# A change to a kernel

A Trainium2 kernel in Tile. Each change is traced through the code before it is run; then its result is given, and at the end why.

## The inputs

From the reference program:

~~~python
D_MODEL = 1024
BATCH = 1
SEQ = 2048
DEPTH = 1
MIX_WIDTH = D_MODEL
ATTN_WIDTH = MIX_WIDTH // 2
LRU_WIDTH = MIX_WIDTH - ATTN_WIDTH
HEAD_DIM = 64
N_ATTN_HEADS = ATTN_WIDTH // HEAD_DIM
LRU_BLOCK = 64
N_LRU_BLOCKS = LRU_WIDTH // LRU_BLOCK
CONV_WIDTH = 4
LRU_C = 8.0
ROPE_THETA = 500000.0
ROPE_DIMS = HEAD_DIM // 4
DILATED_PATTERNS = ((128, 1), (512, 4), (2048, 16))
D_FF = 4 * D_MODEL
IN_COLS = 3 * ATTN_WIDTH + 2 * LRU_WIDTH
EPS = 1e-6
NEG = -1e30
kernel_name = "hybrid_rglru_dilated_attn_adaln_block"
_drawn_inputs = setup_inputs
def setup_inputs(seed: int = 0) -> dict:
    key = jax.random.key(seed)
    ks = jax.random.split(key, 24)
    f32 = jnp.float32
    def nrm(k, shape, scale):
        return jax.random.normal(k, shape, f32) * scale
    x = nrm(ks[0], (BATCH, SEQ, D_MODEL), 1.0)
    c = nrm(ks[1], (BATCH, D_MODEL), 1.0)
    offsets = jax.random.randint(ks[2], (BATCH, 1), 0, 1024, dtype=jnp.int32)
    positions = (offsets + jnp.arange(SEQ, dtype=jnp.int32)[None, :]).astype(jnp.int32)
    w_ada = nrm(ks[3], (DEPTH, D_MODEL, 6 * D_MODEL), 0.5 * D_MODEL ** -0.5)
    b_ada = nrm(ks[4], (DEPTH, 6 * D_MODEL), 0.02)
    norm1_g = 1.0 + nrm(ks[5], (DEPTH, D_MODEL), 0.02)
    w_in = nrm(ks[6], (DEPTH, D_MODEL, IN_COLS), D_MODEL ** -0.5)
    conv_w = nrm(ks[7], (DEPTH, CONV_WIDTH, LRU_WIDTH), CONV_WIDTH ** -0.5)
    conv_b = nrm(ks[8], (DEPTH, LRU_WIDTH), 0.02)
    lru_wa = nrm(ks[9], (DEPTH, 2, N_LRU_BLOCKS, LRU_BLOCK, LRU_BLOCK), LRU_BLOCK ** -0.5)
    lru_ba = nrm(ks[10], (DEPTH, 2, LRU_WIDTH), 0.02)
    lru_wx = nrm(ks[11], (DEPTH, 2, N_LRU_BLOCKS, LRU_BLOCK, LRU_BLOCK), LRU_BLOCK ** -0.5)
    lru_bx = nrm(ks[12], (DEPTH, 2, LRU_WIDTH), 0.02)
    u = jax.random.uniform(ks[13], (DEPTH, 2, LRU_WIDTH), f32, 0.9, 0.999)
    a0 = u ** (1.0 / LRU_C)
    lru_lam = jnp.log(a0) - jnp.log1p(-a0)
    attn_out_g = 1.0 + nrm(ks[14], (DEPTH, ATTN_WIDTH), 0.02)
    lru_out_g = 1.0 + nrm(ks[15], (DEPTH, LRU_WIDTH), 0.02)
    w_out = nrm(ks[16], (DEPTH, MIX_WIDTH, D_MODEL), MIX_WIDTH ** -0.5)
    norm2_g = 1.0 + nrm(ks[17], (DEPTH, D_MODEL), 0.02)
    w_ff1 = nrm(ks[18], (DEPTH, D_MODEL, D_FF), D_MODEL ** -0.5)
    w_ff2 = nrm(ks[19], (DEPTH, D_FF, D_MODEL), D_FF ** -0.5)
    final_g = 1.0 + nrm(ks[20], (D_MODEL,), 0.02)
    return {"x": x, "c": c, "positions": positions, "w_ada": w_ada, "b_ada": b_ada,
            "norm1_g": norm1_g, "w_in": w_in, "conv_w": conv_w, "conv_b": conv_b,
            "lru_wa": lru_wa, "lru_ba": lru_ba, "lru_wx": lru_wx, "lru_bx": lru_bx,
            "lru_lam": lru_lam, "attn_out_g": attn_out_g, "lru_out_g": lru_out_g,
            "w_out": w_out, "norm2_g": norm2_g, "w_ff1": w_ff1, "w_ff2": w_ff2,
            "final_g": final_g}
def setup_inputs(seed=0):
    import zlib
    import numpy as np
    out = dict(_drawn_inputs(seed))
    spreads = {}
    factors = {'norm1_g': 8.0,
     'conv_b': 4.441,
     'lru_ba': 45.1,
     'lru_bx': 39.175,
     'attn_out_g': 122.305,
     'lru_out_g': 122.836,
     'norm2_g': 18.597,
     'final_g': 27.966}
    for name, (base, spread) in spreads.items():
        noise = np.random.default_rng([zlib.crc32(name.encode()), seed]).standard_normal(out[name].shape)
        drawn = base * np.exp(spread * noise) if base else spread * noise
        out[name] = __import__('jax').numpy.asarray(drawn.astype(out[name].dtype))
    for name, factor in factors.items():
        out[name] = (out[name] * factor).astype(out[name].dtype)
    return out
~~~

## The kernel

This version passes the check below. Parts that the changes do not touch are left out, as marked.

~~~python
from contextlib import ExitStack, contextmanager
import numpy as np
import concourse.bass as bass
import concourse.tile as tile
from concourse import mybir
from concourse._compat import with_exitstack
F32 = mybir.dt.float32
F32R = mybir.dt.float32r
BF16 = mybir.dt.bfloat16
I32 = mybir.dt.int32
AF = mybir.ActivationFunctionType
ALU = mybir.AluOpType
AX = mybir.AxisListType
P = 128
S = 2048
D = 1024
NT = S // P
NH = 8
HD = 64
DFF = 4096
# ... lines 21 to 44 left out
def block_kernel(ctx: ExitStack, tc, x, vecs, pos, w_ada, b_ada, fg, w_in, lwa, lwx, w_out, w1, w2, cst, out):
    nc = tc.nc
    V, G, A, T, SY = nc.vector, nc.gpsimd, nc.scalar, nc.tensor, nc.sync
    cp = ctx.enter_context(tc.tile_pool(name="cp", bufs=1))
    sx = ctx.enter_context(tc.tile_pool(name="sx", bufs=1))
    stage = ExitStack()
    sb = [stage.enter_context(tc.tile_pool(name="sb", bufs=1))]
    ps = ctx.enter_context(tc.tile_pool(name="ps", bufs=1, space=bass.MemoryType.PSUM))
    dr = ctx.enter_context(tc.tile_pool(name="dr", bufs=1, space=bass.MemoryType.DRAM))
    BUFS = {"hT": 8, "L8": 6, "wh": 4, "r4": 4, "st": 6, "t2": 8, "bc": 2}
    PBUFS = {"mm": 3, "tr": 2, "g": 3}
    cnt = [0]
    def sbt(tag, shape, dt=F32):
        cnt[0] += 1
        return (sx if tag in ("L8", "st") else sb[0]).tile(list(shape), dt, tag=tag, name=f"{tag}_{cnt[0]}", bufs=BUFS[tag])
    def pst(tag, shape=(P, 512), dt=F32):
        cnt[0] += 1
        return ps.tile(list(shape), dt, tag=tag, name=f"p{tag}_{cnt[0]}", bufs=PBUFS[tag])
    def drt(name, shape, dt=F32):
        return dr.tile(list(shape), dt, tag=name, name=name)
    def cpt(name, shape, dt=F32):
        return cp.tile(list(shape), dt, tag=name, name=name)
    def f(ap):
        return ap.bitcast(F32)
    def mm(o, l, r, st, sp):
        T.matmul(o, l, r, start=st, stop=sp, skip_group_check=True)
    def rnd(eng, o, i):
        if eng is A:
            A.activation(o, i, AF.Copy)
        elif eng is V:
            V.tensor_copy(o, i)
        else:
            G.tensor_scalar(o, i, 1.0, None, ALU.mult)
    ck = cpt("ck", (P, C_KEEP))
    SY.dma_start(ck, cst[:, 0:C_KEEP])
    vr = sbt("t2", (P, P))
    G.memset(vr, 0.0)
    SY.dma_start(vr[0:V_ROWS], vecs)
    ident = ck[:, C_ID:C_ID + P]
    perm = ck[:, C_PM:C_PM + P]
    identb = cpt("identb", (P, P), BF16)
    mb1 = cpt("mb1", (P, 256), BF16)
    mb2 = cpt("mb2", (P, 256), BF16)
    ones = cpt("ones", (P, P))
    V.memset(ones, 1.0)
    junk = cpt("junk", (P, 1024), BF16)
    pc = pst("tr")
    T.transpose(pc[:, 0:P], vr, ident)
    vc = cpt("vc", (P, P))
    V.tensor_copy(vc, pc[:, 0:P])
    sc = cpt("sc", (P, 8))
    A.activation(sc, vc[:, V_C:V_C + 8], AF.Tanh, scale=0.5)
    V.scalar_tensor_tensor(sc, sc, 1.0, vc[:, V_C:V_C + 8], ALU.add, ALU.mult)
    V.tensor_scalar(sc, sc, 0.5, None, ALU.mult)
    Dbc = [drt(f"Dbc{i}", (P, D)) for i in range(2)]
    Dxr = [drt(f"Dxr{j}", (P, S + 8)) for j in range(4)]
    Dh = [[drt(f"Dh{g}_{i}", (P, S)) for i in range(4)] for g in range(2)]
    Dcs = drt("Dcs", (P, 2, 2, 512))
    Dq = [[drt(f"D{n}{i}", (NH, HD, S)) for i in range(2)] for n in "qk"]
    Dv = drt("Dv", (NH, S, HD))
    Dg = [drt(f"Dg{j}", (P, S)) for j in range(4)]
    Drec = [drt(f"Drec{i}", (4, P, S)) for i in range(2)]
    Dat = [drt(f"Dat{i}", (4, P, S)) for i in range(2)]
# ... lines 108 to 114 stand in the diff
    onr = sbt("L8", (2, S))
    G.memset(onr, 1.0)
    hooks = []
    def later(fn, k=1):
        hooks.append([k, fn])
    def tick():
        for h in hooks:
            h[0] -= 1
        due = [h for h in hooks if h[0] <= 0]
        hooks[:] = [h for h in hooks if h[0] > 0]
        for _, fn in due:
            fn()
    side = []
    def step(n=1):
        tick()
        for _ in range(n):
            side[:] = [g for g in side if run(g, 1)]
    def flush():
        while hooks or side:
            step()
    def run(g, n=10 ** 9):
        for _ in range(n):
            if next(g, "end") == "end":
                return False
        return True
    def ada(v, tag):
        acc = sbt(tag, (P, D))
        nxt = None
        for k in range(5):
            t, nxt = nxt, None
            if k < 4:
                nxt = sbt("L8", (P, 2, D))
                SY.dma_start(nxt, w_ada[256 * k:256 * (k + 1), v * D:(v + 1) * D].rearrange("(k p) c -> p k c", p=P))
            if t is not None:
# ... lines 149 to 157 left out
    def ada_cols(v, acc, dst, g_col=None):
        pc = pst("tr")
# ... lines 160 to 164 left out
        if g_col is not None:
            V.scalar_tensor_tensor(dst, dst, 1.0, vc[:, g_col:g_col + 8], ALU.add, ALU.mult)
    def ada_rows(v, acc, i):
        br = sbt("t2", (1, 512)), sbt("t2", (1, 512))
        for hf in range(2):
            SY.dma_start(br[hf], b_ada[v:v + 1, hf * 512:(hf + 1) * 512])
        for hf in range(2):
            s = slice(hf * 512, (hf + 1) * 512)
            p_ = pst("g")
            T.matmul(p_, ones, acc[:, s], start=True, stop=False, skip_group_check=True)
            T.matmul(p_, ones[0:1, :], br[hf], start=False, stop=True, skip_group_check=True)
            t = sbt("st", (P, 512))
            A.activation(t, p_, AF.Copy)
            SY.dma_start(Dbc[i][:, s], t)
    gs1, sh1, gs2, sh2 = (cpt(n, (P, 8)) for n in ("gs1", "sh1", "gs2", "sh2"))
    def more_ada():
        for v, fin in ((4, lambda a: ada_cols(4, a, gs2, V_N2)), (3, lambda a: ada_cols(3, a, sh2)),
                       (2, lambda a: ada_rows(2, a, 0)), (5, lambda a: ada_rows(5, a, 1))):
            acc = None
            for acc in ada(v, "bc"):
# ... lines 185 to 187 left out
        SY.dma_start(dst, bass.AP(tensor=src.tensor, offset=src.offset, ap=[[0, P], [1, n]]))
    def wraw(src):
        raw = sbt("r4", (P, D))
        SY.dma_start(raw, src)
        return raw
    def wsplit(raw, hi_eng, lo_eng, col=None, row=None, tag="wh", row_eng=G):
        if row is not None and col is not None:
            V.scalar_tensor_tensor(raw, raw, col, row, ALU.mult, ALU.mult)
        elif row is not None:
            row_eng.tensor_tensor(raw, raw, row, ALU.mult)
        w = sbt(tag, (P, 2, D), F32R)
        rnd(hi_eng, w[:, 0, :], raw)
        for c in range(2) if lo_eng is G else ():
            cs = slice(512 * c, 512 * (c + 1))
            G.tensor_tensor(w[:, 1, cs], raw[:, cs], f(w[:, 0, cs]), ALU.subtract)
        if lo_eng is V:
            V.tensor_tensor(w[:, 1, :], raw, f(w[:, 0, :]), ALU.subtract)
        return w
    QC, KCOL, VC, XR, GR = (list(range(4 * i, 4 * i + 4)) for i in range(5))
    wjobs = XR + GR + XR + GR + 2 * (QC + KCOL + VC)
    wraws, wready = [], []
    def rawfill(n):
        for _ in range(n):
            if wjobs:
                c = wjobs.pop(0)
                wraws.append((c, wraw(w_in[c])))
    def wfill(n):
        for _ in range(n):
            if not wraws:
                rawfill(1)
            if wraws:
                c, raw = wraws.pop(0)
                w = wsplit(raw, V, G)
                wready.append(w.rearrange("p s (k c) -> p s k c", k=2 if c in VC else 8))
# ... lines 222 to 229 left out
    G.memset(mhalf, -0.5)
    def rstd_g(get, n, out_=None, apart=False):
        rs_n[0] += 1
        v_, y, z = (cp.tile([P, 1], F32, tag=f"r{t}", name=f"r{t}{rs_n[0]}", bufs=8) for t in "vyz")
        V.tensor_scalar(v_, get, 1.0 / n, EPS, ALU.mult, ALU.add)
        yield y
        G.tensor_tensor(y, v_, mhalf[:, 0:1], ALU.pow)
# ... lines 237 to 248 left out
    def tr_bank(ts, k, tag="tr"):
        p_ = pst(tag)
# ... lines 251 to 260 left out
    def tr_evac(hT, k, p_, gs, sh):
        hi = hT[k // 4][:, k % 4, :]
# ... lines 263 to 281 left out
        A.activation(junk, t, AF.Square, accum_out=ss)
        rs = rstd_from(ss, D)
        V.tensor_scalar(t, t, rs[:, 0:1], None, ALU.mult)
    def proj(pt, w, hT):
        n = 0
        for k in range(8):
            hi, lo = hT[k // 4][:, k % 4, :], hT[2 + k // 4][:, k % 4, :]
# ... lines 289 to 311 left out
        A.activation(s1, s1, AF.Tanh, scale=0.7978845608028654 * 0.044715)
# ... lines 313 to 315 left out
    def evac_qk(n):
        def evac(u, g, pt):
            cs = slice(512 * g, 512 * (g + 1))
            scale = 0.125 if n == 0 else 1.0
# ... lines 320 to 348 left out
    for _ in range(3):
# ... lines 350 to 381 left out
    bld = build(xs, hTs[3], gs1, sh1)
# ... lines 383 to 389 left out
    for cols, evac in ((XR, evac_xr), (GR, evac_gr)):
        for e in units(cols, (2, 3), evac):
# ... lines 392 to 406 left out
            if n == 14:
                h0 = hTs[2]
                hTs[0] = new_hT()
                bld = build(xs, hTs[0], gs1, sh1)
# ... lines 411 to 447 left out
    bld = build(xs, hTs[1], gs1, sh1)
# ... lines 449 to 485 left out
    def lru_load(j):
# ... lines 487 to 491 left out
        raw = sbt("t2", (P, 2, 2, 64))
# ... lines 493 to 497 left out
    def lru(j, ld, nxt):
        xr, raw, wg = ld
        for b in range(2):
            s = slice(64 * b, 64 * b + 64)
            r4 = raw[s].rearrange("p d k o -> p (d k) o")
# ... lines 503 to 505 left out
        hi = sbt("L8", (P, S), F32R)
        lo = sbt("L8", (P, S), F32R)
# ... lines 508 to 522 left out
        for i in range(4):
            work = []
            for d, n in ((0, i), (1, 3 - i)):
# ... lines 526 to 528 left out
                for kd in range(2):
                    pg = pst("g")
                    wi = 2 * d + kd
                    mm(pg, wg[:, 0, wi], hi[:, cs], True, False)
                    mm(pg, wg[:, 0, wi], lo[:, cs], False, False)
                    mm(pg, wg[:, 1, wi], hi[:, cs], False, True)
                    t = sbt("t2", (P, 512))
                    A.activation(t, pg, AF.Tanh, scale=0.5, bias=hb[:, 8 * kd + 4 * d + j:8 * kd + 4 * d + j + 1])
                    th.append(t)
                tr, ti = th
                a = sbt("t2", (P, 512))
                A.activation(a, tr, AF.Exp, scale=k_, bias=k_)
                q = sbt("t2", (P, 512))
                k2_ = lk2[:, 4 * d + j:4 * d + j + 1]
                A.activation(q, tr, AF.Exp, scale=k2_, bias=k2_)
                A.activation(tr, tr, AF.Tanh, scale=k_, bias=k_)
                work.append((d, cs, a, tr, ti, q))
                yield 3.2
            for d, cs, a, tr, ti, q in work:
                V.scalar_tensor_tensor(tr, q, 1.0, tr, ALU.add, ALU.mult)
                V.scalar_tensor_tensor(ti, ti, 1.0, xc[:, cs], ALU.add, ALU.mult)
            yield 2.4
            for d, cs, a, tr, ti, q in work:
                A.activation(tr, tr, AF.Sqrt, scale=-1.0)
            yield 3.2
            for d, cs, a, tr, ti, q in work:
                V.scalar_tensor_tensor(ti, ti, 0.5, tr, ALU.mult, ALU.mult)
# ... lines 556 to 562 left out
            if i >= 2:
                for d, cs, a, tr, ti, q in work:
                    G.tensor_tensor(H[:, cs], H[:, cs], q, ALU.add)
            yield 2.4
        g_ = sbt("L8", (P, S), F32R)
        SY.dma_start(f(g_), Dg[j])
        yield 2.5
        for n in range(4):
# ... lines 571 to 573 left out
            G.tensor_tensor(H[:, cs].bitcast(F32R), H[:, cs], f(g_[:, cs]), ALU.subtract)
# ... lines 575 to 579 left out
    def all_lru():
        nxt = [lru_load(0)]
        for j in range(4):
            yield from lru(j, nxt.pop(0), nxt)
    def v_half(ws, g, i, s, pt):
        hT = hTs[g]
        if pt is None:
            pt = pst("mm")
        ts = slice(i * P, (i + 1) * P)
        for k in range(4 * s, 4 * s + 4):
            w = ws[k // 2]
            hi, lo = hT[k // 4][:, k % 4, ts], hT[2 + k // 4][:, k % 4, ts]
            for n, (l, r) in enumerate(((hi, w[:, 0, k % 2]), (hi, w[:, 1, k % 2]), (lo, w[:, 0, k % 2]))):
                mm(pt, l, r, k == 0 and n == 0, k == 7 and n == 2)
        if s == 0:
            return pt
        vt = sbt("st", (P, NH, HD))
        A.activation(vt, pt.rearrange("p (h d) -> p h d", h=NH), AF.Copy)
# ... lines 598 to 616 left out
        hTs[g] = new_hT()
        for i in range(4):
            SY.dma_start(f(hTs[g][i]).rearrange("p k t -> p (k t)"), Dh[g - 2][i])
    def wout_units(r0, gcol, tag):
        row = sbt("bc", (P, D))
        SY.dma_start(row, Dbc[0])
        ws = []
        for k in range(4):
            raw = wraw(w_out[r0 + k * P:r0 + (k + 1) * P, :])
            ws.append(wsplit(raw, V, G, col=vc[:, gcol + k:gcol + k + 1], row=row, tag=tag))
            yield ws
    def wout_load(t, Dsrc, st_=None, apart=False):
        if st_ is None:
            st_ = sbt("r4", (P, 2, 4, P), F32R)
        ts = slice(t * P, (t + 1) * P)
        for j0, j1 in ((0, 3), (3, 4)) if apart else ((0, 4),):
            for i in range(2):
                SY.dma_start(f(st_[:, i, j0:j1]), Dsrc[i][j0:j1, :, ts].rearrange("j p t -> p j t"))
        return st_[:, 0], st_[:, 1]
    def wout_tile(st_, ws, evac):
        bk = []
        for hf in range(2):
            pt = pst("mm")
            cs = slice(512 * hf, 512 * (hf + 1))
            n = 0
            for k in range(4):
                for l, r in ((st_[0][:, k], ws[k][:, 0, cs]), (st_[0][:, k], ws[k][:, 1, cs]),
                             (st_[1][:, k], ws[k][:, 0, cs])):
                    mm(pt, l, r, n == 0, n == 11)
                    n += 1
            bk.append((hf, cs, pt))
        for b in bk:
# ... lines 649 to 655 stand in the diff
        sm = sbt("st", (P, 4, P))
        V.tensor_tensor(sm, f(o[1][0]), f(o[1][1]), ALU.add)
        yield
        A.activation(sm, sm, AF.Square)
        yield
        V.tensor_tensor(sm[:, 0:2], sm[:, 0:2], sm[:, 2:4], ALU.add)
        V.tensor_tensor(sm[:, 0], sm[:, 0], sm[:, 1], ALU.add)
        yield
        pq = pst("g")
        T.matmul(pq[:, 0:1], sm[:, 0], ones[:, 0:1], start=True, stop=True)
        for o[2] in rstd_g(pq[:, 0:1], 512):
            yield
        o[3] = True
    def out_l(t):
        o = lx.pop(t)
        xt = o[0]
        def evac(hf, cs, pt):
            while not o[3]:
                step()
            V.scalar_tensor_tensor(xt[:, cs], pt, o[2][:, 0:1], xt[:, cs], ALU.mult, ALU.add)
        wout_tile(o[1], wl, evac)
        later(lambda: SY.dma_start(Dxl[t], xt), 1)
    mk = sbt("st", (P, 512))
    SY.dma_start(mk, cst[:, C_MK:C_MK + 512])
    V.tensor_copy(identb, ident)
    V.tensor_copy(mb1, mk[:, 0:256])
    V.tensor_copy(mb2, mk[:, 256:512])
    mw1 = mb1.unsqueeze(1).to_broadcast((P, 2, 256))
    mw2 = mb2.unsqueeze(1).to_broadcast((P, 2, 256))
    mw3 = mb1[:, 64:192].unsqueeze(1).to_broadcast((P, 4, 128))
    class Head:
        pass
    def load_head(h, tag="hT"):
        H = Head()
        H.h, H.v = h, [None] * 3
        H.QA, H.QB, H.KA, H.KB = (sbt(tag, (P, S), F32R) for _ in range(4))
# ... lines 692 to 695 left out
        G.memset(f(H.QB)[64:66], 0.0)
        H.mc = cp.tile([P, 48], F32, tag="mc", name=f"mc{h}", bufs=2)
        return H
    def load_v(H, tag="L8", parts=(0, 1, 2)):
        h = H.h
        for i in parts:
            v = H.v[i] = sbt(tag, (P, 16, 66))
            G.memset(v[:, :, 64:65], 1.0)
            G.memset(v[:, :, 65:66], 0.0)
# ... lines 705 to 710 left out
    def clip(lo, n, step=1):
        a, b = max(lo, 0), min(lo + 256, n)
        return a, b, a - lo
    def maxpass(H):
        QA, QB, KA, KB, mc = H.QA, H.QB, H.KA, H.KB, H.mc
        def bank(p_, blocks):
            for e, (q0, qs, k0, ks, nk, off, idx) in enumerate(blocks):
                qsl = slice(q0, q0 + qs * 127 + 1, qs)
                ksl = slice(k0, k0 + ks * (nk - 1) + 1, ks)
                mm(p_[:, e, 0:nk], QA[:, qsl], KA[:, ksl], True, False)
                mm(p_[:, e, 0:nk], QB[0:66, qsl], KB[0:66, ksl], False, True)
            for e, (q0, qs, k0, ks, nk, off, idx) in enumerate(blocks):
                V.tensor_tensor_reduce(junk[:, 0:nk], p_[:, e, 0:nk], mb1[:, off:off + nk], 1.0, -3e38, ALU.add,
                                       ALU.max, mc[:, idx:idx + 1])
        for i in range(8):
            bl = []
            for qt in (2 * i, 2 * i + 1):
                a, b, off = clip(128 * qt - 64, S)
                bl.append((128 * qt, 1, a, 1, b - a, off, qt))
            bank(pst("tr", (P, 2, 256)), bl)
            yield
        for c in range(4):
            for mh in range(2):
                bl = []
                for m in (2 * mh, 2 * mh + 1):
                    a, b, off = clip(128 * m - 64, 512)
                    bl.append((512 * m + c, 4, 4 * a + c, 4, b - a, off, 16 + 4 * c + m))
                bank(pst("tr", (P, 2, 256)), bl)
                yield
        for c in range(4):
            bank(pst("tr", (P, 4, 128)), [(r, 16, r, 16, 128, 64, 32 + r) for r in range(c, 16, 4)])
            yield
    def mrows(H):
        mc = H.mc
        R2 = sbt("st", (P, 4, 32, 4))
# ... lines 746 to 748 left out
        R3 = sbt("st", (P, 8, 16))
# ... lines 750 to 752 left out
        p_ = pst("tr", (P, 4, 128))
        T.transpose(p_[0:16, 0], mc[:, 0:16], ident)
        for m in range(4):
            T.matmul(p_[0:16, 1], ck[:, C_S2 + 16 * m:C_S2 + 16 * m + 16],
                     R2[:, m].rearrange("p a c -> p (a c)"), start=(m == 0), stop=(m == 3), skip_group_check=True)
        T.matmul(p_[0:16, 2], ck[:, C_S3:C_S3 + 16], R3.rearrange("p a r -> p (a r)"), start=True, stop=True,
                 skip_group_check=True)
        yield
        M = cp.tile([16, 128], F32, tag="M", name=f"M{H.h}", bufs=1)
        V.tensor_reduce(M, p_[0:16, 0:3].rearrange("p x t -> p t x"), AX.X, ALU.max)
        mh = cp.tile([16, 128], F32R, tag="mh", name=f"mh{H.h}", bufs=1)
        ml = cp.tile([16, 128], F32R, tag="ml", name=f"ml{H.h}", bufs=1)
        yield
        A.activation(mh, M, AF.Copy, scale=-1.0)
        yield
        V.scalar_tensor_tensor(ml, M, -1.0, f(mh), ALU.mult, ALU.subtract)
        yield
        for i, s in enumerate((mh, ml)):
            SY.dma_start(f(H.QB)[64 + i:65 + i, :].rearrange("o (r t) -> o r t", t=128), f(s))
    def softmax_bank(pS):
        pf = sbt("t2", (P, 512))
        A.activation(pf, pS, AF.Exp)
        return pf
    def pv_mm(o, v, p_, first):
        mm(o[0:66], v, p_, first, True)
    def attend(H):
# ... lines 779 to 787 left out
        bank = {}
        def pv1(i, pf):
            for e in range(2):
                kt = 2 * i + e
                a, b, off = clip(128 * kt - 64, S)
                for g in range(4):
                    lo, hi = max(a, 512 * g), min(b, 512 * (g + 1))
# ... lines 795 to 817 left out
        def pv2(cm, pf):
# ... lines 819 to 821 left out
            for e in range(2):
                m = 2 * mh + e
                lo, hi = max(32 * m - 16, 0), min(32 * m + 48, 128)
# ... lines 825 to 834 left out
        for c in range(4):
            for mh in range(2):
# ... lines 837 to 839 left out
                for e in range(2):
                    m = 2 * mh + e
                    lo, hi = max(32 * m - 16, 0), min(32 * m + 48, 128)
# ... lines 843 to 864 left out
    def finish_head(H):
# ... lines 866 to 869 left out
        for _ in range(3):
# ... lines 871 to 873 left out
        for _ in range(2):
            yield
        Lb = []
        for hf in range(2):
            Lb.append(sbt("bc", (64, D)))
            src = Drl[h][:, hf * D:(hf + 1) * D]
            SY.dma_start(Lb[hf], bass.AP(tensor=src.tensor, offset=src.offset, ap=[[0, 64], [1, D]]))
        for _ in range(3):
            yield
        hi = [None] * 4
        eng = V if h == NH - 1 else G
        for n in range(7):
            for i, what in ((n, 0), (n - 1, 1), (n - 2, 2), (n - 3, 3)):
# ... lines 887 to 890 left out
                if what == 0:
                    eng.tensor_tensor(acc[0:64, cs], acc[0:64, cs], Lb[q // 2][:, q % 2 * 512:(q % 2 + 1) * 512],
                                      ALU.mult)
                elif what == 1:
                    hi[q] = sbt("st", (64, 512), F32R)
                    A.activation(hi[q], acc[0:64, cs], AF.Copy)
                elif what == 2:
                    eng.tensor_tensor(acc[0:64, cs].bitcast(F32R), acc[0:64, cs], f(hi[q]), ALU.subtract)
                else:
                    SY.dma_start(Dat[0][u, 64 * e:64 * e + 64, cs], f(hi[q]))
# ... lines 901 to 905 left out
    def rest():
# ... lines 907 to 909 left out
        for n in v_groups(0, 1):
            if n == 2:
                cs23 = sbt("L8", (P, 2, 2, 512))
# ... lines 913 to 927 left out
        for n in v_groups(2, 3):
            if n == 0:
                heads[0] = load_head(0, "L8")
                mx = maxpass(heads[0])
            if n >= 1:
                run(mx, 5)
            if n == 4:
                run(mx)
                side.append(mrows(heads[0]))
            if n >= 0:
                step(2)
# ... lines 939 to 950 left out
    run(lr_)
    flush()
# ... lines 953 to 957 left out
    load_v(hd, "hT", (0,))
    tl = 0
    for h in range(NH):
        nxt = load_head(h + 1) if h + 1 < NH else None
        if h == 0:
            load_v(hd, "hT", (1, 2))
        for _ in range(plan[h]):
# ... lines 965 to 967 left out
        more = list(range(tl, min(tl + plan[h + 1], tl + 2)))
        at, mx = attend(hd), maxpass(nxt) if nxt is not None else iter(())
        wu = wout_units(512, V_LG, "wh") if h == 0 else wout_units(0, V_AG, "hT") if nxt is None else iter(())
        n, going = 0, nxt is not None
        while run(at, 1):
            if going and not run(mx, 2 if n % MX == MX - 1 else 1):
                going = False
                side.append(mrows(nxt))
            step()
            n += 1
            if nxt is not None and n in ((9, 10) if h == 0 else LN) and more:
                t = more.pop(0)
                load_l(t)
                later(lambda t=t: side.append(sumsq(lx[t])), LD)
            if n % 2 == 1:
                wu_ = next(wu, None)
                if h == 0:
                    wl = wu_ or wl
                elif nxt is None:
                    wa = wu_ or wa
            if nxt is None and n in (11, 12):
                load_l(more[n - 11])
                later(lambda n=n: side.append(sumsq(lx[more[n - 11]])), 5)
        if going:
            run(mx)
            side.append(mrows(nxt))
        flush()
        if nxt is not None:
            load_v(nxt)
        fin = finish_head(hd)
        next(fin)
        side.append(fin)
# ... lines 1000 to 1006 stand in the diff
        side.append(sumsq(lx[t]))
    out_l(tl + 1)
    flush()
    out_l(tl + 2)
    out_l(tl + 3)
    flush()
    order = list(range(8, 16)) + list(range(8))
    la_, xn = {}, {}
    def load_a(t):
        if t % 2 == 0:
            la_["pair"] = sbt("L8", (P, 2, D))
        xt = la_["pair"][:, t % 2]
        st_ = wout_load(t, Dat, apart=t in order[:3])
        SY.dma_start(xt, Dxl[t])
        la_[t] = [xt, st_, None, False]
    def norm2(t, xt):
        ss = cp.tile([P, 1], F32, tag="ss1", name=f"ss1_{t}", bufs=4)
        A.activation(junk, xt, AF.Square, accum_out=ss)
        yield
# ... lines 1026 to 1034 stand in the diff
        xt = o[0]
        def evac(hf, cs, pt):
            while not o[3]:
                step()
            V.scalar_tensor_tensor(xt[:, cs], pt, o[2][:, 0:1], xt[:, cs], ALU.mult, ALU.add)
# ... lines 1040 to 1053 stand in the diff
            for t_ in order[:3]:
                load_a(t_)
            for t_ in order[:2]:
                side.append(sumsq(la_[t_]))
        if i + 2 < NT:
            side.append(sumsq(la_[order[i + 2]]))
        out_a(t)
        if i % 4 == 1 and i > 4:
# ... lines 1062 to 1223 stand in the diff
            for l, r in ((w[:, 0, ks], hi[:, k]), (w[:, 0, ks], lo[:, k]), (w[:, 1, ks], hi[:, k])):
                mm(pt, l, r, n == 0, n == 11)
                n += 1
        after = [g for g in after if run(g, 1)]
        if prev is not None:
            g = evac1(*prev)
# ... lines 1230 to 1240 stand in the diff
    steps2 = [(m, p) for m in ORD2 for p in range(NP)]
    N2 = len(steps2)
    C = {}
    gate2, fgb = sbt("row", (P, D)), sbt("row", (P, D))
    raws2, wts2, hraw, hids = {}, {}, {}, {}
    TILES = {i: [8 + 4 * (i - 1) + e for e in range(4)] + [4 * (i - 1) + e for e in range(4)] for i in (1, 2)}
    def ld2(s):
        m, p = steps2[s]
        x_, sg, y_ = RIGHT[m]
        t = sbt("w2", (P, 2, 512))
        for i, blk in enumerate((x_, y_) if sg else (x_,)):
            r0, j = (p + NP * (blk // 10 - 1)) * P, blk % 10 - 1
            SY.dma_start(t[:, i], w2[r0:r0 + P, 512 * j:512 * (j + 1)])
        raws2[s] = (t[:, 0], t[:, 1])
        hraw[s] = sbt("xr", (P, 2, 512))
        SY.dma_start(hraw[s], Dhx[m][p])
    def prep2(s):
        m, p = steps2[s]
        x_, y_ = raws2.pop(s)
        if RIGHT[m][1]:
            t = sbt("st", (P, 512))
            signed(V, t, x_, RIGHT[m][1], y_)
            if m == 6:
                V.tensor_tensor(t, t, gate2[:, 512:], ALU.mult)
        else:
            t = x_
        w = sbt("wf", (P, 2, 512), F32R)
        halves(t, w[:, 0], w[:, 1], V)
        wts2[s] = w
        r_ = hraw.pop(s)
        h = sbt("L8", (P, 2, 2, 512), F32R)
        A.activation(h[:, 0], r_, AF.Copy)
        for e in range(2):
            G.tensor_tensor(h[:, 1, e], r_[:, e], f(h[:, 0, e]), ALU.subtract)
        hids[s] = h.rearrange("p s a t -> p s (a t)")
    def evac2(m, i, pt):
        t1, t2 = TILES[1][i], TILES[2][i]
        d1, d2 = slice(0, 512), slice(512, D)
        if m == 4:
            C[t1], C[t2] = sbt("C", (P, D)), sbt("C", (P, D))
            A.activation(C[t1][:, d1], pt, AF.Copy)
            V.tensor_copy(C[t2][:, d1], pt)
        elif m == 2:
            V.tensor_tensor(C[t2][:, d1], pt, C[t2][:, d1], ALU.add)
            A.activation(C[t2][:, d2], pt, AF.Copy, scale=-1.0)
        elif m == 7:
            V.tensor_tensor(C[t1][:, d1], pt, C[t1][:, d1], ALU.add)
        elif m == 3:
            A.activation(C[t1][:, d2], pt, AF.Copy)
            V.tensor_tensor(C[t2][:, d2], pt, C[t2][:, d2], ALU.add)
        elif m == 5:
            V.tensor_tensor(C[t1][:, d2], pt, C[t1][:, d2], ALU.add)
            V.tensor_tensor(C[t1][:, d1], C[t1][:, d1], pt, ALU.subtract)
        elif m == 1:
            V.tensor_tensor(C[t1][:, d1], pt, C[t1][:, d1], ALU.add)
            V.tensor_tensor(C[t2][:, d2], pt, C[t2][:, d2], ALU.add)
        else:
            V.tensor_tensor(C[t2][:, d2], pt, C[t2][:, d2], ALU.add)
            side.append(final(t2))
    def resid(t, eng):
        xt = sbt("xt", (P, D))
        SY.dma_start(xt, Dx1[t])
        yield
        for hf in range(2):
            cs = slice(512 * hf, 512 * (hf + 1))
            eng.tensor_tensor(C[t][:, cs], C[t][:, cs], gate2[:, cs], ALU.mult)
        yield
        for hf in range(2):
            cs = slice(512 * hf, 512 * (hf + 1))
            eng.tensor_tensor(C[t][:, cs], C[t][:, cs], xt[:, cs], ALU.add)
    def final(t):
        xt = C[t]
        cnt[0] += 1
        ss = cp.tile([P, 1], F32, tag="ss1", name=f"ssf_{cnt[0]}", bufs=4)
        A.activation(junk, xt, AF.Square, accum_out=ss)
        yield
        for r in rstd_g(ss, D):
            yield
        V.scalar_tensor_tensor(xt, xt, r[:, 0:1], fgb, ALU.mult, ALU.mult)
        SY.dma_start(out[t * P:(t + 1) * P, :], xt)
# ... lines 1321 to 1331 left out
    bcast_row(fgb, fg, D)
# ... lines 1333 to 1335 left out
    for s, (m, p) in enumerate(steps2):
# ... lines 1337 to 1340 left out
        w, h = wts2.pop(s), hids.pop(s)
        if p == 0:
            pts = [pst(("mm", "g", "tr")[i % 3]) for i in range(8)]
        for i in range(8):
            ts = slice(i * P, (i + 1) * P)
            mm(pts[i], h[:, 0, ts], w[:, 0], p == 0, False)
            mm(pts[i], h[:, 0, ts], w[:, 1], False, False)
            mm(pts[i], h[:, 1, ts], w[:, 0], False, p == NP - 1)
            if p == NP - 1:
                evac2(m, i, pts[i])
                if m == 6:
                    step(2)
        if m == ORD2[-1]:
            if p == 0:
                fin = finals()
            if p >= 1:
                run(fin, 6)
    run(fin)
    flush()
_SHAPES = [("x", (S, D)), ("vecs", (V_ROWS, P)), ("pos", (1, S)), ("w_ada", (D, 6 * D)), ("b_ada", (6, D)),
           ("fg", (1, D)), ("w_in", (20, P, D)), ("lwa", (2, 8, 64, 64)),
           ("lwx", (2, 8, 64, 64)), ("w_out", (D, D)), ("w1", (DFF // P, P, D)), ("w2", (DFF, D)), ("cst", (P, C_COLS))]
# ... lines 1363 to 1380 left out
def kernel(**inputs):
# ... lines 1382 to 1384 left out
    data = lay_out(inputs)
    arrays, args = {}, []
    for name, shape in _SHAPES:
        arrays[f"in_{name}"] = data[name]
        args.append(nc.dram_tensor(f"in_{name}", shape, mybir.dt.from_np(data[name].dtype), kind="ExternalInput").ap())
# ... lines 1390 to 1394 left out
~~~

## The check

Each version is built for the chip and then run in the instruction-level simulator with its race detector on. The run must end, and the outputs must be finite and agree with the reference within bounds. A version can fail by a data race, a semaphore race, a deadlock, NaN or inf, wrong values, a read of memory that it has not written, or a refusal by the build. The simulator fills memory that was never written with NaN and refuses most reads of bytes that still belong to an earlier tile. Tile gives a tile its slot at its first write; tiles of one tag take their slots in the order in which the code first writes them, while other ready work may be reordered; a deadlock over slots is found when the kernel is built.

## Change 1, to the kernel above

~~~diff
--- before.py
+++ after.py
@@ -108,7 +108,7 @@
     Dxl = [drt(f"Dxl{t}", (P, D)) for t in range(NT)]
     Dx1 = [drt(f"Dx1{t}", (P, D)) for t in range(NT)]
     Dh2 = [{(k, j): drt(f"Dh2{a}{k}{j}", (P, 4, 512)) for k in (1, 2) for j in (1, 2)} for a in range(2)]
-    Dhh = [{i: drt(f"Dhh{a}{i}", (16, P, 512)) for i in (12, 21)} for a in range(2)]
+    Dhc = {m: drt(f"Dhc{m}", (P, 4, 512)) for m in (1, 3, 4, 6, 7)}
     Dhx = {m: drt(f"Dhx{m}", (16, P, 2, 512)) for m in range(1, 8)}
     Drl = [drt(f"Drl{h}", (1, S)) for h in range(NH)]
     Done = drt("Done", (2, S))
@@ -649,7 +649,12 @@
             evac(*b)
     lx = {}
     def load_l(t, tag="r4"):
-        xt, st_ = sbt(tag, (P, D)), sbt(tag, (P, 2, 4, P), F32R)
+        if tag == "L8":
+            if t % 2 == 0:
+                lx["pair"] = sbt(tag, (P, 2, D)), sbt(tag, (P, 2, 2, 4, P), F32R)
+            xt, st_ = (e[:, t % 2] for e in lx["pair"])
+        else:
+            xt, st_ = sbt(tag, (P, D)), sbt(tag, (P, 2, 4, P), F32R)
         SY.dma_start(xt, x[t * P:(t + 1) * P, :])
         lx[t] = [xt, wout_load(t, Drec, st_), None, False]
     def sumsq(o):
@@ -1000,7 +1005,7 @@
         hd = nxt
     run(wu)
     for t in (tl + 2, tl + 3):
-        load_l(t, "hT")
+        load_l(t, "L8")
     out_l(tl)
     step(6)
     for t in (tl + 2, tl + 3):
@@ -1026,9 +1031,6 @@
         later(lambda: SY.dma_start(Dx1[t], xt), 1)
         for r2 in rstd_g(ss, D):
             yield
-        if t % 2 == 0:
-            xn["pair"] = sbt("L8", (P, 2, D))
-        xn[t] = xn["pair"][:, t % 2]
         V.tensor_scalar(xn[t], xt, r2[:, 0:1], None, ALU.mult)
     def out_a(t):
         o = la_.pop(t)
@@ -1040,14 +1042,162 @@
             if hf == 0:
                 step(2)
         wout_tile(o[1], wa, evac)
+        if t % 2 == 0:
+            xn["pair"] = sbt("L8", (P, 2, D))
+        xn[t] = xn["pair"][:, t % 2]
         side.append(norm2(t, xt))
+    LEFT = {1: (11, 1, 22), 2: (21, 1, 22), 3: (11, 0, 0), 4: (22, 0, 0), 5: (11, 1, 12), 6: (21, -1, 11), 7: (12, -1, 22)}
+    RIGHT = {1: (11, 1, 22), 2: (11, 0, 0), 3: (12, -1, 22), 4: (21, -1, 11), 5: (22, 0, 0), 6: (11, 1, 12), 7: (21, 1, 22)}
+    NP = DFF // P // 2
+    bks = {}
+    def signed(eng, o, a, sign, b):
+        eng.tensor_tensor(o, a, b, ALU.add if sign > 0 else ALU.subtract)
+    def halves(raw, hi, lo, lo_eng):
+        A.activation(hi, raw, AF.Copy)
+        lo_eng.tensor_tensor(lo, raw, f(hi), ALU.subtract)
+    def operand(m, tag):
+        bks[m] = sbt(tag, (P, 4, 512), F32R), sbt(tag, (P, 4, 512), F32R)
     def build2(a, j, ts):
-        for k in range(8):
+        one, two = (2, 4) if j == 1 else (5, 3)
+        keep = {}
+        if a == 0:
+            for m in (one, two):
+                operand(m, "hT" if j == 1 else "wh")
+        for k in range(8) if j == 1 else (4, 5, 6, 7, 0, 1, 2, 3):
             p_ = tr_bank(ts, k)
+            t = sbt("st" if a else "t2", (P, 512))
+            A.activation(t, p_, AF.Identity, scale=gs2[:, k:k + 1], bias=sh2[:, k:k + 1])
+            yield
+            SY.dma_start(Dh2[a][k // 4 + 1, j][:, k % 4], t)
+            if a == 0:
+                q = k % 4
+                if q not in keep:
+                    keep[q] = t
+                    halves(t, bks[one][0][:, q], bks[one][1][:, q], V)
+                else:
+                    u = keep[q]
+                    G.tensor_tensor(u, t, u, ALU.subtract)
+                    halves(u, bks[two][0][:, q], bks[two][1][:, q], V)
+    OA, OB = (2, 4, 5, 3), (1, 6, 7)
+    steps1 = [(0, m, p) for o in (OA, OB) for p in (0, 1) for m in o]
+    steps1 += [(a, m, p) for a in range(2) for p in range(0 if a else 2, NP) for m in OA + OB]
+    N1 = len(steps1)
+    raws1, wslot, xslot = {}, [], []
+    xn_ = [0]
+    def w1_load(p, u):
+        t = sbt("r4", (P, D))
+        SY.dma_start(t, w1[p + NP * u])
+        raws1[p, u + 1] = t
+    def w1_prep(s):
+        _, m, p = steps1[s]
+        x_, sg, y_ = LEFT[m]
+        x_, y_ = (raws1[p, b // 10][:, 512 * (b % 10 - 1):512 * (b % 10)] if b else None for b in (x_, y_))
+        t = x_
+        if sg:
             t = sbt("st", (P, 512))
-            A.activation(t, p_, AF.Identity, scale=gs2[:, k:k + 1], bias=sh2[:, k:k + 1])
-            yield
-            SY.dma_start(Dh2[a][k // 4 + 1, j][:, k % 4], t)
+            signed(G, t, x_, sg, y_)
+        w = wslot[(s + 4) % 6]
+        halves(t, w[:, 0], w[:, 1], V)
+    def new_slots():
+        t = sbt("L8", (P, 2, 2, 512), F32R)
+        return [t[:, 0], t[:, 1]]
+    def b_prep(a, m):
+        x_, sg, y_ = RIGHT[m]
+        hi, lo = bks[m]
+        q = []
+        def load(k):
+            t = [sbt("st", (P, 512))]
+            if a and sg:
+                SY.dma_start(t[0], Dhc[m][:, k])
+            else:
+                SY.dma_start(t[0], Dh2[a][x_ // 10, x_ % 10][:, k])
+                if sg:
+                    t.append(sbt("st", (P, 512)))
+                    SY.dma_start(t[1], Dh2[a][y_ // 10, y_ % 10][:, k])
+            q.append(t)
+        ahead = 2 if a else 1
+        for k in range(ahead):
+            load(k)
+        yield
+        for k in range(4):
+            if k + ahead < 4:
+                load(k + ahead)
+            t = q.pop(0)
+            if len(t) > 1:
+                signed(G, t[0], t[0], sg, t[1])
+            halves(t[0], hi[:, k], lo[:, k], G if a and k == 3 else V)
+            yield
+    def sums2():
+        for m in Dhc:
+            x_, sg, y_ = RIGHT[m]
+            for k in range(4):
+                t, t2 = sbt("st", (P, 512)), sbt("st", (P, 512))
+                SY.dma_start(t, Dh2[1][x_ // 10, x_ % 10][:, k])
+                SY.dma_start(t2, Dh2[1][y_ // 10, y_ % 10][:, k])
+                yield
+                signed(G, t, t, sg, t2)
+                yield
+                SY.dma_start(Dhc[m][:, k], t)
+                yield
+    blk = {}
+    def sq_relu(t):
+        A.activation(t, t, AF.Relu)
+        A.activation(t, t, AF.Square)
+    def put(a, m, p, t):
+        SY.dma_start(Dhx[m][p][:, a], t)
+    def new_x():
+        xn_[0] += 1
+        return xslot[xn_[0] % len(xslot)]
+    def evac1(s, pt):
+        a, m, p = steps1[s]
+        if m == 2:
+            blk[p, 21], blk[p, 22] = sbt("t2", (P, 512)), sbt("t2", (P, 512))
+            A.activation(blk[p, 21], pt, AF.Copy)
+            A.activation(blk[p, 22], pt, AF.Copy, scale=-1.0)
+        elif m == 4:
+            h = blk[p, 11] = sbt("t2", (P, 512))
+            A.activation(h, pt, AF.Copy)
+            V.tensor_tensor(blk[p, 21], pt, blk[p, 21], ALU.add)
+            yield
+            sq_relu(blk[p, 21])
+        elif m == 5:
+            h = blk[p, 12] = sbt("t2", (P, 512))
+            A.activation(h, pt, AF.Copy)
+            V.tensor_tensor(blk[p, 11], blk[p, 11], pt, ALU.subtract)
+        elif m == 3:
+            V.tensor_tensor(blk[p, 12], pt, blk[p, 12], ALU.add)
+            V.tensor_tensor(blk[p, 22], pt, blk[p, 22], ALU.add)
+            yield
+            sq_relu(blk[p, 12])
+        elif m == 1:
+            V.tensor_tensor(blk[p, 22], pt, blk[p, 22], ALU.add)
+            V.tensor_tensor(blk[p, 11], pt, blk[p, 11], ALU.add)
+        elif m == 6:
+            h = blk[p, 22]
+            V.tensor_tensor(h, pt, h, ALU.add)
+            sq_relu(h)
+            yield
+            x2, x7 = new_x(), new_x()
+            V.tensor_tensor(x7, blk[p, 21], h, ALU.subtract)
+            G.tensor_tensor(x2, blk[p, 12], h, ALU.add)
+            yield
+            put(a, 4, p, h)
+            put(a, 7, p, x7)
+            put(a, 2, p, x2)
+        else:
+            h, h22, x5, x6 = (blk.pop((p, i)) for i in (11, 22, 21, 12))
+            V.tensor_tensor(h, pt, h, ALU.add)
+            sq_relu(h)
+            yield
+            x1_ = new_x()
+            V.tensor_tensor(x5, x5, h, ALU.add)
+            G.tensor_tensor(x6, x6, h, ALU.subtract)
+            G.tensor_tensor(x1_, h, h22, ALU.add)
+            yield
+            put(a, 3, p, h)
+            put(a, 5, p, x5)
+            put(a, 6, p, x6)
+            put(a, 1, p, x1_)
     bld = []
     for i, t in enumerate(order):
         if i == 0:
@@ -1062,162 +1212,45 @@
             t0 = order[i - 5]
             bld.append(build2((i - 5) // 8, (i - 5) // 4 % 2 + 1, [xn[e] for e in range(t0, t0 + 4)]))
         step(2)
-        bld = [b for b in bld if run(b, 3)]
+        bld = [b for b in bld if run(b, 4)]
         if i + 3 < NT:
             load_a(order[i + 3])
-    flush()
+        if i == 13:
+            w1_load(0, 1)
+        if i == 14:
+            w1_load(0, 0)
     for b in bld:
         run(b)
-    run(build2(1, 2, [xn[e] for e in range(4, 8)]))
-    LEFT = {1: (11, 1, 22), 2: (21, 1, 22), 3: (11, 0, 0), 4: (22, 0, 0), 5: (11, 1, 12), 6: (21, -1, 11), 7: (12, -1, 22)}
-    RIGHT = {1: (11, 1, 22), 2: (11, 0, 0), 3: (12, -1, 22), 4: (21, -1, 11), 5: (22, 0, 0), 6: (11, 1, 12), 7: (21, 1, 22)}
-    stage.close()
-    NP = DFF // P // 2
-    BUFS.update({"c21": NP, "c11": NP, "c22": NP, "wr": 4, "wf": 3, "hx": 7})
-    st1 = ExitStack()
-    sb[0] = st1.enter_context(tc.tile_pool(name="f1", bufs=1, reuse_waits="tile"))
-    banks = [0]
-    def bank():
-        banks[0] += 1
-        return pst(("mm", "g", "tr", "mm", "g", "tr", "mm", "g")[banks[0] % 8])
-    def signed(eng, o, a, sign, b):
-        eng.tensor_tensor(o, a, b, ALU.add if sign > 0 else ALU.subtract)
-    def halves(raw, hi, lo, lo_eng):
-        A.activation(hi, raw, AF.Copy)
-        lo_eng.tensor_tensor(lo, raw, f(hi), ALU.subtract)
-    ORD1 = (2, 4, 5, 3, 1, 6, 7)
-    steps1 = [(a, m, p) for a in range(2) for m in ORD1 for p in range(NP)]
-    raws1, wts1, bks = {}, {}, {}
-    def w1_load(s):
-        _, m, p = steps1[s]
-        x_, sg, y_ = LEFT[m]
-        t = sbt("wr", (P, 2, 512))
-        if sg and x_ // 10 == y_ // 10:
-            u = p + NP * (x_ // 10 - 1)
-            SY.dma_start(t.rearrange("p a c -> p (a c)"), w1[u])
-            raws1[s] = (t[:, x_ % 10 - 1], t[:, y_ % 10 - 1])
-            return
-        for i, blk in enumerate((x_, y_) if sg else (x_,)):
-            k = blk % 10 - 1
-            SY.dma_start(t[:, i], w1[p + NP * (blk // 10 - 1)][:, 512 * k:512 * (k + 1)])
-        raws1[s] = (t[:, 0], t[:, 1])
-    def w1_prep(s):
-        _, m, p = steps1[s]
-        x_, y_ = raws1.pop(s)
-        if LEFT[m][1]:
-            t = sbt("st", (P, 512))
-            signed(V, t, x_, LEFT[m][1], y_)
-        else:
-            t = x_
-        w = sbt("wf", (P, 2, 512), F32R)
-        halves(t, w[:, 0], w[:, 1], V if m == 7 else G)
-        wts1[s] = w
-    def b_prep(a, m):
-        hi, lo = sbt("L8", (P, 4, 512), F32R), sbt("L8", (P, 4, 512), F32R)
-        bks[a, m] = (hi, lo)
-        x_, sg, y_ = RIGHT[m]
-        for k in range(4):
-            t = sbt("st", (P, 512))
-            SY.dma_start(t, Dh2[a][x_ // 10, x_ % 10][:, k])
-            if sg:
-                t2 = sbt("st", (P, 512))
-                SY.dma_start(t2, Dh2[a][y_ // 10, y_ % 10][:, k])
-            yield
-            if sg:
-                signed(V, t, t, sg, t2)
-            halves(t, hi[:, k], lo[:, k], V)
-            yield
-    c = {}
-    hx = {}
-    def sq_relu_v(t):
-        V.scalar_tensor_tensor(t, t, 0.0, t, ALU.max, ALU.mult)
-    def sq_relu_a(t):
-        A.activation(t, t, AF.Relu)
-        A.activation(t, t, AF.Square)
-    def new_c(kind, p):
-        c[kind, p] = sbt("c21" if kind == 12 else f"c{kind}", (P, 512))
-        return c[kind, p]
-    def hx_load(s):
-        a, m, p = steps1[s]
-        if m in (6, 7):
-            for i in (12, 21):
-                hx[s, i] = sbt("hx", (P, 512))
-                SY.dma_start(hx[s, i], Dhh[a][i][p])
-    def put(a, m, p, t):
-        SY.dma_start(Dhx[m][p][:, a], t)
-    def evac1(s, pt):
-        a, m, p = steps1[s]
-        if m == 2:
-            A.activation(new_c(21, p), pt, AF.Copy)
-            A.activation(new_c(22, p), pt, AF.Copy, scale=-1.0)
-        elif m == 4:
-            A.activation(new_c(11, p), pt, AF.Copy)
-            h = c.pop((21, p))
-            V.tensor_tensor(h, pt, h, ALU.add)
-            yield
-            sq_relu_v(h)
-            yield
-            SY.dma_start(Dhh[a][21][p], h)
-        elif m == 5:
-            A.activation(new_c(12, p), pt, AF.Copy)
-            V.tensor_tensor(c[11, p], c[11, p], pt, ALU.subtract)
-        elif m == 3:
-            h = c.pop((12, p))
-            V.tensor_tensor(h, pt, h, ALU.add)
-            V.tensor_tensor(c[22, p], pt, c[22, p], ALU.add)
-            yield
-            sq_relu_v(h)
-            yield
-            SY.dma_start(Dhh[a][12][p], h)
-        elif m == 1:
-            V.tensor_tensor(c[11, p], pt, c[11, p], ALU.add)
-            V.tensor_tensor(c[22, p], pt, c[22, p], ALU.add)
-        elif m == 6:
-            h = c[22, p]
-            V.tensor_tensor(h, pt, h, ALU.add)
-            sq_relu_a(h)
-            yield
-            x2, x7 = hx.pop((s, 12)), hx.pop((s, 21))
-            V.tensor_tensor(x2, x2, h, ALU.add)
-            V.tensor_tensor(x7, x7, h, ALU.subtract)
-            yield
-            put(a, 4, p, h)
-            put(a, 2, p, x2)
-            put(a, 7, p, x7)
-        else:
-            h, h22 = c.pop((11, p)), c.pop((22, p))
-            V.tensor_tensor(h, pt, h, ALU.add)
-            sq_relu_a(h)
-            yield
-            x1_, x5, x6 = sbt("st", (P, 512)), hx.pop((s, 21)), hx.pop((s, 12))
-            V.tensor_tensor(x5, x5, h, ALU.add)
-            G.tensor_tensor(x1_, h, h22, ALU.add)
-            G.tensor_tensor(x6, x6, h, ALU.subtract)
-            yield
-            put(a, 3, p, h)
-            put(a, 5, p, x5)
-            put(a, 1, p, x1_)
-            put(a, 6, p, x6)
-    N1 = len(steps1)
-    LW, LP = 4, 2
-    for s in range(LW):
-        w1_load(s)
-    run(b_prep(0, ORD1[0]))
+    PB = ("mm", "g", "tr", "mm", "g", "tr", "mm", "g")
+    LP = 3
+    wslot += new_slots() + new_slots() + new_slots()
+    for m in (1, 6):
+        operand(m, "hT")
+    xslot += [t[:, 512 * e:512 * (e + 1)] for t in (sbt("bc", (P, D)), sbt("bc", (P, D))) for e in range(2)]
     for s in range(LP):
         w1_prep(s)
-    after, bp, prev = [], iter(()), None
+    w1_load(1, 1)
+    w1_load(1, 0)
+    loads = [(p, u) for p in list(range(2, NP)) + list(range(NP)) for u in (1, 0)]
+    after, prev = [], None
+    bp = [b_prep(0, 1), b_prep(0, 6)]
+    sm = sums2()
     for s, (a, m, p) in enumerate(steps1):
-        if p == 2:
-            nxt = steps1[s + NP - 2][:2] if s + NP - 2 < N1 else None
-            bp = b_prep(*nxt) if nxt is not None else iter(())
-        if s + LW < N1:
-            w1_load(s + LW)
-        if s + 2 < N1:
-            hx_load(s + 2)
+        if s == 6:
+            flush()
+            run(build2(1, 2, [xn[e] for e in range(4, 8)]))
+            operand(7, "L8")
+            t = sbt("L8", (P, 4, 512))
+            xslot += [t[:, e] for e in range(4)]
+            bp.append(b_prep(0, 7))
         if s + LP < N1:
             w1_prep(s + LP)
-        w, (hi, lo) = wts1.pop(s), bks[a, m]
-        pt = bank()
+            if steps1[s + LP][1] == 7:
+                for _ in range(2):
+                    if loads:
+                        w1_load(*loads.pop(0))
+        w, (hi, lo) = wslot[(s + 4) % 6], bks[m]
+        pt = pst(PB[s % 8])
         n = 0
         for k in range(4):
             ks = slice(k * P, (k + 1) * P)
@@ -1230,11 +1263,20 @@
             if run(g, 1):
                 after.append(g)
         prev = (s, pt)
-        run(bp, 1)
+        if s < 6:
+            step(2)
+        for _ in range(4 if s > 20 else 3):
+            if bp and not run(bp[0], 1):
+                bp.pop(0)
+        if a == 0 and p == NP - 1:
+            bp.append(b_prep(1, m))
+            run(bp[-1], 1)
+        if s > 20 and a == 0 and p < NP - 1:
+            run(sm, 1)
     after.append(evac1(*prev))
     while after:
         after = [g for g in after if run(g, 1)]
-    st1.close()
+    stage.close()
     BUFS.update({"C": NT, "xr": 4, "w2": 4, "wf": 4, "xt": 2, "row": 2})
     sb[0] = ctx.enter_context(tc.tile_pool(name="f2", bufs=1, reuse_waits="tile"))
     ORD2 = (4, 2, 7, 3, 5, 1, 6)
~~~

### Trace

1. The hunks in order.
 - `Dhh` goes and `Dhc` (5 DRAM tiles, (P,4,512)) comes.
 - `load_l` gains an "L8" pair form, and the tail calls it with "L8" instead of "hT".
 - The xn pair allocation moves from `norm2` to `out_a`.
 - `build2` now also fills operands `bks[2,4]` (tag hT) and `bks[5,3]` (tag wh), with t2 tiles for a == 0.
 - The first FF pass runs in p-major order. It uses r4 for w1, six persistent `wslot` halves in three L8 tiles, t2 for `blk`, and bc plus L8 for `xslot`.
 - `sums2` is new, and `flush` with `build2(1, 2)` moves to s == 6.
 - Pool f1 is removed, and `stage.close()` now follows the pass.

2. `load_l(t, "L8")`. Its tiles are (P,2,D) and (P,2,2,4,P), both 8 KiB. The slices give (P,D) and (P,2,4,P), which `wout_load` accepts. Could `lx["pair"]` be missing? The code handles tiles tl..tl+3 last and NT is 16, so tl+2 = 14 is even and creates the pair; 15 reuses it. The `plan` list is left out, but the tail count fixes this.

3. Is `xn[t]` read before it is written, now that the name exists earlier? For i = 5, 9, 13 the steps before the build are as they were. The earlier code built its list from names set only at the `tensor_scalar` write, so those writes were already emitted. For tiles 4..7, `flush()` precedes `build2(1, 2)` and drains every `norm2`. Closed.

4. `build2` values.
 - j = 1, k = 0..3 is block 11, which goes to `bks[2]`, and `RIGHT[2]` is (11,0,0). k = 4..7 is block 21, and `G.tensor_tensor(u, t, u, ALU.subtract)` gives 21-11, which is `RIGHT[4]`.
 - j = 2 starts at k = 4: block 22 goes to `bks[5]`, then 12-22 to `bks[3]`. Both match.
 - `u` overwrites a tile that the `Dh2` DMA reads. The DMA is emitted before it, so Tile orders the write after the read.
 - t2 holds four kept tiles plus the current one, out of 8.

5. Operand slots.
 - hT: `wa` takes 4, operands 2 and 4 take 4, a total of 8. Operands 1 and 6 first write after the last `out_a`, when `wa`'s four are released.
 - wh: operands 5 and 3 take all 4, after `wl` ended with `out_l(tl + 3)`.
 - L8: three wslot tiles, xn 4/5, xn 6/7 and la 6/7 make 6. At s == 6 the last three are finished, and operand 7 (two) plus the `xslot` tile make 6 again. No release depends on one of the new tiles.

6. r4. `st_` of order[12..15] fills four. `w1_load(0, 1)` at i = 13 follows order[12]'s use, and i = 14 follows order[13]'s. The two loads of p = 1 follow the last two tiles. Afterwards a pair is loaded only after `w1_prep` of an m == 7 step: at s = 7 prep 10 is (0,7,0), the last reader of p = 0, and p = 2 loads. Its first prep is index 14. The last a = 0 trips bring p = 0 and 1 back for a = 1. `raws1` therefore always holds the right p.

7. `wslot[(s + 4) % 6]` is the index for both write and read. At step s the prep of s+3 writes (s+7)%6 = (s+1)%6, last read by step s-3, whose matmuls are already emitted. At s = 0 that is slot 1, while slots 4, 5, 0 hold steps 0, 1, 2. Closed by tracked write-after-read.

8. `b_prep` timing.
 - a = 0: m = 1 and 6 need six runs each at three per step, so they are done by s = 3, before s = 8 and 9. m = 7 starts at s = 6 and ends at s = 7, before s = 10.
 - a = 1 is appended at (0, m, 15), after that step's matmuls. m = 2 finishes its four halves in the next step. m = 7 is finished at (1,5,0), ahead of (1,7,0), and m = 6 at (1,4,0), ahead of (1,6,0).
 - st tiles held across these steps peak at about four, one more during a load, with a brief one from `w1_prep`: within 6.

9. `sums2` needs 5*4*3 = 60 runs. The condition `s > 20 and a == 0 and p < NP - 1` spans s = 21..104, 84 runs. It reads `Dh2[1]`, complete since s == 6, and all `Dhc` writes are emitted before the first `b_prep(1, ...)` read near s = 105. The keys 1, 3, 4, 6, 7 are exactly those with a sign.

10. `evac1`. Could m = 7 pop `blk` before m = 6 reads it? m = 6's first part runs in step 7's trip. In the next trip `after` runs first, so its second part reads `blk[p, 21]` and `blk[p, 12]`; only then does m = 7 pop. m = 7's in-place changes to `x5` and `x6` come one trip later. The final while loop keeps that order. The products are h22, h21-h22, h12+h22, h11, h21+h11, h12-h11 and h11+h22, under the same numbers as in the removed code.

11. t2 in this pass: p = 0 and 1 hold 8 at s = 7. The next first write, for step 14's evacuation, follows p = 0's last puts in trips 12 and 13. `xslot` has 8 entries by its first use at the m = 6 evacuation; rotation reuse is tracked.

12. PSUM at s == 6: step 5's bank is tag "tr" (PB[5]), unevacuated while `build2(1, 2)` takes tr banks. Does this lock? Step 2's tr bank is free, so the builds can cycle through it. Step 5's evacuation needs only a t2 tile and its operands, not the build. Each matmul stays in one 2 KiB bank with `start` on its first, as the Trainium skill's PSUM page requires.

13. Engine legality: every `G` operand in the changed code is SBUF (st, t2, r4, xslot, `bks`), so GpSimd's ban on PSUM in the Trainium skill holds. `V` takes one PSUM input. The pass's F32R operands (`wslot`, `bks`) are written as F32R by `halves`. `Dhh`, `hx` and `wr` have no printed reader left, and "wf" is still set in the later `BUFS.update`. `stage.close()` follows the drained `after` list, so no stage tile is used later.

14. Forecast: no fault follows from the printed lines. The riskiest access is the a = 1 refill of `bks[m]` while a = 0 ends; it is closed by `bp.append(b_prep(1, m))` standing after the step's matmuls. What remains is slot pressure in L8 and tr, where the counts fit exactly. A pass is expected.

Verdict before the run: it passes the check (chance of passing: 80 in 100).

### Result

The version passed the check. It also gave the right result on a Trainium2 chip.

## Why change 1 passed

A near version read memory that it had not written, or went out of bounds:

~~~text
RuntimeError: Attempt to read data for sbuf tensor L8_1676_10877 (id: 1228) accessed memory that's potentially conflicting with
  - L8_1589_10359 (line 59, id: 1151)
~~~

From that version to this one (the hunks that bear on the fault; 4 others are left out):

~~~diff
--- before.py
+++ after.py
@@ -1105,17 +1105,26 @@
         x_, sg, y_ = RIGHT[m]
         hi, lo = bks[m]
+        q = []
+        def load(k):
+            t = [sbt("st", (P, 512))]
+            if a and sg:
+                SY.dma_start(t[0], Dhc[m][:, k])
+            else:
+                SY.dma_start(t[0], Dh2[a][x_ // 10, x_ % 10][:, k])
+                if sg:
+                    t.append(sbt("st", (P, 512)))
+                    SY.dma_start(t[1], Dh2[a][y_ // 10, y_ % 10][:, k])
+            q.append(t)
+        ahead = 2 if a else 1
+        for k in range(ahead):
+            load(k)
+        yield
         for k in range(4):
-            t = sbt("st", (P, 512))
-            if a and sg:
-                SY.dma_start(t, Dhc[m][:, k])
-            else:
-                SY.dma_start(t, Dh2[a][x_ // 10, x_ % 10][:, k])
-                if sg:
-                    t2 = sbt("st", (P, 512))
-                    SY.dma_start(t2, Dh2[a][y_ // 10, y_ % 10][:, k])
-            yield
-            if sg and not a:
-                signed(G, t, t, sg, t2)
-            halves(t, hi[:, k], lo[:, k], G if a and k == 3 else V)
+            if k + ahead < 4:
+                load(k + ahead)
+            t = q.pop(0)
+            if len(t) > 1:
+                signed(G, t[0], t[0], sg, t[1])
+            halves(t[0], hi[:, k], lo[:, k], G if a and k == 3 else V)
             yield
     def sums2():
@@ -1226,5 +1234,5 @@
     loads = [(p, u) for p in list(range(2, NP)) + list(range(NP)) for u in (1, 0)]
     after, prev = [], None
-    bp = [b_prep(0, 1)]
+    bp = [b_prep(0, 1), b_prep(0, 6)]
     sm = sums2()
     for s, (a, m, p) in enumerate(steps1):
@@ -1235,5 +1243,5 @@
             t = sbt("L8", (P, 4, 512))
             xslot += [t[:, e] for e in range(4)]
-            bp += [b_prep(0, 6), b_prep(0, 7)]
+            bp.append(b_prep(0, 7))
         if s + LP < N1:
             w1_prep(s + LP)
@@ -1258,9 +1266,10 @@
         if s < 6:
             step(2)
+        for _ in range(4 if s > 20 else 3):
+            if bp and not run(bp[0], 1):
+                bp.pop(0)
         if a == 0 and p == NP - 1:
             bp.append(b_prep(1, m))
-        for _ in range(3 if s < 14 or bp and len(bp) > 1 else 2):
-            if bp and not run(bp[0], 1):
-                bp.pop(0)
+            run(bp[-1], 1)
         if s > 20 and a == 0 and p < NP - 1:
             run(sm, 1)
~~~

The tightest place is `operand(7, "L8")`, created at s == 6 and read at s = 10, the step (0, 7, 0). All four `halves` into `bks[7]` must be emitted by the end of trip 9.

In the near version `bp += [b_prep(0, 6), b_prep(0, 7)]` queued both at s == 6, and `b_prep` yielded twice per k: nine runs each. At three runs a trip, m = 6 used trips 6, 7 and 8. Trip 9 gave m = 7 three runs, so only k = 0 was written. Step 10 then read k = 1 of an L8 tile never filled there, whose bytes had belonged to an older L8 tile. The message fits: a read of `L8_1676_10877` against `L8_1589_10359`. Likely the former is an operand 7 tile; the message does not name it.

Here `bp = [b_prep(0, 1), b_prep(0, 6)]` starts m = 6 early, and one k per run after the loading run makes six runs. m = 1 takes trips 0 and 1, m = 6 trips 2 and 3, m = 7 trips 6 and 7. The rule, from code and message: Tile cannot order a read behind a write that the code emits later.

The trace in hindsight. The forecast was right. Step 8 decided it: six runs each, m = 6 done by s = 3, m = 7 by s = 7, before s = 10; recounted, these hold. So do its a = 1 counts, step 9's 60 of 84 runs and step 7's slot indices. In step 10, "step 7's trip" is read as the trip of the m == 7 step (s = 10 for p = 0). Step 14 named the a = 1 refill as riskiest; the near version's failure is the a = 0 fill of `bks[7]`, which step 8 had closed. The result settles the doubt left there over L8 and tr slots. Step 2 touched the left-out `plan` but rested on NT.

To carry over. When operand preparation is spread over a step loop by generators, count the runs each needs and is given, including those queued ahead, and check that the last write is emitted before the first matmul that reads it.
